# A change to a kernel

A Trainium2 kernel in raw Bass. Each change is traced through the code before it is run; then its result is given, and at the end why.

## The inputs

From the reference program:

~~~python
D_MODEL = 1024
BATCH = 1
SEQ = 256
DEPTH = 2
POOL_WINDOWS = (2, 4, 8, 16)
POOL_GROUPS = len(POOL_WINDOWS)
POOL_GROUP_DIM = D_MODEL // POOL_GROUPS
POOL_WIDTH = POOL_GROUPS * POOL_GROUP_DIM
ATTN_GROUPS = ((128, 1), (512, 4), (2048, 16))
HEADS_PER_GROUP = 4
N_HEADS = HEADS_PER_GROUP * len(ATTN_GROUPS)
HEAD_DIM = D_MODEL // 8
ATTN_WIDTH = N_HEADS * HEAD_DIM
ATTN_OUT = HEADS_PER_GROUP * HEAD_DIM
Q_BLOCK = 64
NEG_INF = -1e30
N_BUCKETS = 32
MAX_DISTANCE = 1024
D_FF = ((8 * D_MODEL // 3 + 255) // 256) * 256
CONV_WIDTH = 3
EPS = 1e-6
SPLITS = [int(s) for s in np.cumsum([POOL_WIDTH, ATTN_WIDTH, ATTN_WIDTH, ATTN_WIDTH, D_MODEL])]
IN_WIDTH = POOL_WIDTH + 3 * ATTN_WIDTH + 2 * D_MODEL
DEPTH_2 = 1
GRID_W = 64
CTX_LEN = 256
HEAD_DIM_2 = D_MODEL // 16
A_HEADS = 4
B_HEADS = 4
C_HEADS = 8
A_WIDTH = A_HEADS * HEAD_DIM_2
B_WIDTH = B_HEADS * HEAD_DIM_2
C_WIDTH = C_HEADS * HEAD_DIM_2
MIX_WIDTH = A_WIDTH + B_WIDTH + C_WIDTH
HGRN_CHUNK = 16
def setup_inputs(seed=0):
    out = dict(first_inputs(seed))
    for name, value in second_inputs(seed + 1).items():
        if name != "x":
            out[name + "_2"] = value
    return out
def setup_inputs(seed=0):
    import zlib
    import numpy as np
    out = dict(_drawn_inputs(seed))
    spreads = {}
    factors = {'pool_scale': 3.872,
     'norm1': 3.139,
     'conv_b': 17.528,
     'rel_bias': 2.947,
     'norm1_gain_2': 7.641,
     'norm2_gain_2': 36.6,
     'b_ada_2': 2.704,
     'hgrn_gn_gain_2': 64.0,
     'rwkv_w_up_2': 32.208,
     'rwkv_a0_2': 8.0,
     'rwkv_kk_scale_2': 64.0,
     'rwkv_k_a_2': 8.0,
     'rwkv_ln_gain_2': 64.0,
     'rwkv_ln_bias_2': 64.0,
     'na_q_gain_2': 64.0,
     'na_k_gain_2': 64.0,
     'na_rpb_2': 64.0,
     'b_router_group_2': 51.848,
     'b_router_expert_2': 64.0,
     'norm2': 5.626,
     'ctx_2': 3.043,
     'c_ctx_2': 4.304,
     'rwkv_w0_2': 8.0}
    for name, (base, spread) in spreads.items():
        noise = np.random.default_rng([zlib.crc32(name.encode()), seed]).standard_normal(out[name].shape)
        drawn = base * np.exp(spread * noise) if base else spread * noise
        out[name] = jnp.asarray(drawn.astype(out[name].dtype))
    for name, factor in factors.items():
        out[name] = (out[name] * factor).astype(out[name].dtype)
    return out
~~~

## The kernel

This version passes the check below. Parts that the changes do not touch are left out, as marked.

~~~python
from contextlib import ExitStack
import numpy as np
import concourse.bass as bass
from concourse import mybir
F32 = mybir.dt.float32
U32 = mybir.dt.uint32
ALU = mybir.AluOpType
ACT = mybir.ActivationFunctionType
AX_X = mybir.AxisListType.X
P = 128
D = 1024
KT = D // P
S = 256
# ... lines 14 to 18 left out
BLOCK = 4096
# ... lines 20 to 29 left out
AW = N_HEADS * HD
# ... lines 31 to 40 left out
    jobs = [("x1", j, "dve") for j in range(4)]
# ... lines 42 to 119 left out
def first_constants():
    hot = np.zeros((N_BUCKETS + 1, NG, 512), np.float32)
    for g, (window, dilation) in enumerate(GROUPS):
# ... lines 123 to 126 left out
        for i, x in enumerate(d.tolist()):
# ... lines 128 to 131 left out
    for g, w in enumerate(POOL_WINDOWS):
# ... lines 133 to 138 left out
CTX = 256
T2 = S + CTX
# ... lines 141 to 153 left out
CH = 64
NCH = T2 // CH
# ... lines 156 to 165 left out
    VEC2[_name] = (_r, _n)
    _r += _n
N_VEC2 = _r
# ... lines 169 to 175 stand in the diff
AREAS2 = (48, 6832, 17664, 23744, 27840)
IN_CHANNELS = {("aq", 0): (0, (0, P)), ("ff", 0): (2, (0,)), ("ff", 1): (2, (P,)), ("fb", 0): (3, (0,)), ("fb", 1): (3, (P,)),
               ("cq", 0): (5, (0, P)), ("cq", 1): (6, (0, P)), ("ck", 0): (7, (0,)), ("ck", 1): (7, (P,)),
# ... lines 179 to 187 left out
SPLIT_BEHIND = {("aq", 0): 3, ("ag", 0): 4, ("ff", 1): 5, ("fb", 1): 6, ("ai", 1): 7, ("cq", 0): 8, ("ck", 0): 9, ("ck", 1): 10,
                ("cv", 1): 11, ("b", 0): 13, ("b", 2): 14, ("b", 4): 15}
def step_chunks(i):
# ... lines 191 to 202 stand in the diff
def mixer_steps():
    steps = [("proj", job) for job in (("aq", 0), ("ag", 0), ("ff", 0), ("ff", 1), ("fb", 0), ("fb", 1), ("ai", 0), ("ai", 1),
                                       ("cq", 0), ("cq", 1))]
    steps += [("carry", 0), ("diag", 0)]
    beside = [("ck", j) for j in range(4)] + [("cv", j) for j in range(3)]
# ... lines 208 to 216 stand in the diff
        if step == "proj" and g in SPLIT_BEHIND:
            with_splits.append(("split", SPLIT_BEHIND[g]))
            if g == ("fb", 1):
                with_splits.append(("carry_in", 0))
        if step == "hsum":
            with_splits.append(("split", 12))
    steps = with_splits
    i = 0
    for n, group_step in enumerate(GROUP_STEPS):
        steps.append(("group", group_step))
        if group_step in PREPARE:
# ... lines 228 to 233 stand in the diff
    assert i == NA_STEPS
# ... lines 235 to 243 stand in the diff
        return [("wz", g, "act"), ("az", g, "act")]
    if stage == "products":
        return [("LH", g, "act"), ("LT", g, "act"), ("L1", g, "act"), ("tk", g, "act"), ("ta", g, "act"), ("tkk", g, "act"),
                ("M2T", g, "dve"), ("NN", g, "dve")]
    if stage == "G":
        return [("W2", g, "act"), ("G", g, "act")]
    if stage == "H":
        return [("HN", g, "act"), ("H", g, "act"), ("PH", g, "dve")]
    if stage == "Psi":
        return [("PS", g, "act"), ("GT", g, "act")]
    n = int(stage[-1])
    if stage[0] == "M":
# ... lines 256 to 259 left out
def second_plan():
    jobs = [("vec", 0, "dve")]
    jobs += [("xc", j, "dve") for j in range(4)] + [("xl", j, "dve") for j in range(4)]
    for step, g in MIXER_STEPS:
        if step == "proj":
            jobs.append(g + ("dve" if g[0] == "b" else "act",))
# ... lines 266 to 272 left out
            jobs += [("cross", j, "act") for j in range(2)]
        elif step == "hsum":
            jobs += [("ho", t, "act") for t in range(2)]
# ... lines 276 to 282 stand in the diff
            jobs += [("kn", j, "dve") for j in range(2)]
        elif step == "vtok":
            jobs += [("vt", j, "act") for j in range(2)] + [("vh", 0, "act")]
        elif step == "near":
# ... lines 287 to 289 left out
            elif part_of == 1 and p:
                jobs.append(("no", p - 1, "dve"))
            elif part_of == 5:
                jobs += [("nt", 2 * p + i, "act") for i in range(2)]
        elif step == "group":
            jobs += group_jobs(*g)
    jobs.append(("mt", 0, "act"))
# ... lines 297 to 306 left out
JOB2 = {(name, j): n for n, (name, j, _) in enumerate(JOBS2)}
# ... lines 308 to 311 left out
def taken_order():
    order = list(EMPTIED_ORDER)
    for p in range(NA_PAIRS):
        late = ("ns", 2 * p + 1, "dve")
        order.remove(late)
        at = MIXER_STEPS.index(("near", NA_PARTS * p + 1))
        behind = [job for step, g in MIXER_STEPS[:at] if step == "group" for job in group_jobs(*g)]
# ... lines 319 to 323 left out
QUADS = ("vt", "ta", "tkk", "LT", "L1", "M2T", "T1", "XU", "W2", "G", "H", "PH", "PS")
def second_banks():
    order = [job[:2] for job in EMPTIED_ORDER if job[0] != "wout"]
    for j, after in enumerate((("st", 4), ("st", 5), ("y", 0), ("y", 0))):
        order.insert(order.index(after) + 1 + (j == 3), ("wout", j))
    bank, earlier, n = {}, {}, 0
    emptied_at = {job[:2]: at for at, job in enumerate(taken_order())}
    last, taken_at = [None] * 8, [-1] * 8
    tail = False
    for job in order:
        own = 1
        if job == ("mt", 0):
# ... lines 336 to 344 left out
        elif job[0] in QUADS:
# ... lines 346 to 400 left out
class Area:
    pass
# ... lines 403 to 410 left out
def build(nc, d, out):
    ctx = ExitStack()
    with ctx:
# ... lines 414 to 423 left out
        wring = sb("wring", [P, SLOTS, BLOCK])
# ... lines 425 to 427 left out
        ident = sb("ident", [P, P])
# ... lines 429 to 447 left out
        at = [0]
        def part(*shape):
            n = int(np.prod(shape))
            v = R[:, at[0]:at[0] + n]
            at[0] += n
            if len(shape) == 1:
                return v
            names = "abcd"[:len(shape)]
            return v.rearrange(f"p ({' '.join(names)}) -> p {' '.join(names)}", **dict(zip(names, shape)))
# ... lines 457 to 470 left out
        vtok = part(ST, AW)
# ... lines 472 to 485 left out
        at[0] = logit_at
# ... lines 487 to 591 left out
        at[0] = 0
# ... lines 593 to 616 left out
        st = part(80)
# ... lines 618 to 622 left out
        pB_r, pB_k, pB_v = part(2, S), part(2, T2), part(2, T2)
        ctxb = R[:, at[0] - 2 * S - 4 * T2:at[0] - 2 * S - 4 * T2 + ST * D].rearrange("p (t n) -> p t n", t=ST)
        pB_w, pB_a, pB_g = part(T2), part(T2), part(S)
# ... lines 626 to 628 left out
        assert x_area <= mark and x_area - 896 - 7 * RPB_C >= x_area - 2 * S - 4 * T2 - 2 * T2 - S + ST * D
        mixflat = mixtok[:, :, :].rearrange("p t n -> p (t n)")
        normf, vrows = mixflat[:, 0:D], mixflat[:, D:D + P]
        cq, ck, cv = part(4, S), part(4, T2), part(4, 512)
# ... lines 633 to 637 left out
        spread_of = attn_c[0:8, P + 2 * S + 78:P + 2 * S + 78 + 4 * P]
# ... lines 639 to 642 left out
        fF, kF, fB, kB = part(2, T2), part(2, T2), part(2, T2), part(2, T2)
# ... lines 644 to 647 left out
        hT = part(KT, T2)
# ... lines 649 to 653 left out
        assert at[0] <= R_SIZE - BLOCK, at[0]
        assert (e_area, route_area, f_area, n_area - KT * T2, n_area) == AREAS2, (e_area, route_area, f_area, n_area - KT * T2, n_area)
        def raw2(n, ring):
            o, width = (n % 2) * (BLOCK // 2), IN2[n][1]
# ... lines 658 to 663 left out
        nL = mixtok[:, :, A_W:A_W + T2]
# ... lines 665 to 667 left out
        ring_at = [2 * BLOCK]
        def ring_part(*shape):
            n = int(np.prod(shape))
            v = wring[:, :, :].rearrange("p s n -> p (s n)")[:, ring_at[0]:ring_at[0] + n]
            ring_at[0] += n
            if len(shape) == 1:
                return v
            names = "abcd"[:len(shape)]
            return v.rearrange(f"p ({' '.join(names)}) -> p {' '.join(names)}", **dict(zip(names, shape)))
        XS, XP = ring_part(2, S), ring_part(2, S)
        Qd, Kd = ring_part(2, 2, S), ring_part(2, 2, S)
        Ksum = ring_part(2, S)
        AT, ATx = ring_part(2, ST, 2, P), ring_part(2, 2, 2, P)
        kcT, hst = ring_part(2, ST, A_W), ring_part(2, 2, P)
        assert ring_at[0] <= SLOTS * BLOCK
# ... lines 683 to 703 stand in the diff
        kk_sq = (ring_part(T2), ring_part(T2))
# ... lines 705 to 714 stand in the diff
        at[0] = R_SIZE - BLOCK
        ahead = [Area(), Area()]
        w = ahead[0]
        w.sw, w.aa, w.cc, w.tmp1, w.kap, w.kh, w.alp = part(T2), part(T2), part(T2), part(T2), part(T2), part(T2), part(T2)
        w.tmp2, w.dend = part(S), st[:, 32:40]
        w = ahead[1]
        w.tmp2, w.dend = part(S), st[:, 0:8]
        assert at[0] <= R_SIZE
        w.sw, w.aa, w.cc, w.tmp1 = (states[:, 2 * i:2 * i + 2, :, :].rearrange("p a g t -> p (a g t)") for i in range(4))
        w.kap, w.kh, w.alp = (x.rearrange("p c t -> p (c t)") for x in (Psi[:, 2, :, :], Psi[:, 3, :, :], PhiT[:, 2, :, :]))
        def inputs_of(g):
            return (work if g < 2 else ahead)[g % 2]
        at[0] = x_area
        yb, ysq, nSA, bo, gg = part(8, 64), part(8, 64), part(4, LCH, 64), part(8), part(8, 64)
        assert at[0] <= r_area
        at[0] = route_area
# ... lines 731 to 740 left out
        ring_more = [R[:, R_SIZE - (i + 1) * BLOCK:R_SIZE - i * BLOCK] for i in range(more)]
        assert at[0] <= R_SIZE - (more - 1) * BLOCK, (at[0], "router")
        h2T = part(KT, S)
        assert at[0] <= x_area
        at[0] = turn_area
# ... lines 746 to 755 left out
        assert at[0] <= R_SIZE - more * BLOCK, (at[0], "experts")
# ... lines 757 to 760 left out
        full2, moe_full, moe_used = sem("full2"), sem("moe_full"), sem("moe_used")
# ... lines 762 to 770 left out
        dve_emptied2 = sem("dve_emptied2")
# ... lines 772 to 789 left out
        def wait_emptied2(eng, job):
            who, n = EMPTIED2[job]
            eng.wait_ge(act_emptied2 if who == "act" else dve_emptied2, n)
# ... lines 793 to 816 left out
        def mod_col(c, part_of, k):
            m = VEC2["mod"][0] + 16 * c + 8 * part_of + k
            return cols2[:, m:m + 1]
# ... lines 820 to 828 stand in the diff
        @block.sync
        def _(sp):
            def source(l, name, j):
# ... lines 832 to 1049 left out
        def _(pe):
# ... lines 1051 to 1064 left out
            def keep_clock(b, left, right, n):
                for _ in range(n):
                    pe.matmul(b, left, right, start=True, stop=True)
# ... lines 1068 to 1080 left out
            for l in range(DEPTH):
# ... lines 1082 to 1212 left out
                for i in range(N_DOWN):
                    if l == DEPTH - 1 and i == 3:
                        wait_emptied(pe, l, ("up", FT - 1))
                        pe.wait_ge(vec_in, 16 * N_VEC2_DMA)
                        pe.transpose(bank2("vec", 0)[:, 0:N_VEC2], vrows[0:N_VEC2, :], ident[0:N_VEC2, 0:N_VEC2]).then_inc(full2, 1)
# ... lines 1218 to 1233 left out
            def fill(name, j):
                n = JOB2[(name, j)]
                assert n == done2[0], (name, j, JOBS2[done2[0]])
                done2[0] += 1
                return open_bank(name, j)
            def open_bank(name, j):
                for job in EARLIER2[(name, j)]:
                    wait_emptied2(pe, job)
                return pair2(name, j) if name in QUADS else bank2(name, j)
# ... lines 1243 to 1274 left out
            def turn4(name, j, src):
                b = fill(name, j)
                for kk_ in range(2):
                    for t in range(ST):
                        mm = pe.transpose(b[:, kk_ * S + t * P:kk_ * S + t * P + P], src(2 * j + kk_, t), ident[:, :])
# ... lines 1280 to 1288 left out
            def to_parity(b, lhs, rhs):
                for n in range(NCH // 2):
# ... lines 1291 to 1296 left out
            def to_heads(b, *terms):
                for n in range(NCH // 2):
                    for i, (lhs, rhs) in enumerate(terms):
# ... lines 1300 to 1312 left out
            def level(name, j, parts):
                b = [fill(name, j + par) for par in range(2)]
                for i, (q_of, k_of, pr, ts, tq) in enumerate(parts):
# ... lines 1316 to 1321 left out
            idn = lambda q, c: ident[q, q]
# ... lines 1323 to 1325 left out
            every, lat = range(NCH), range(LCH)
            def group_step(stage, g):
                dr, pr = g // 2, g % 2
                w, x = work[pr], inputs_of(g)
                if stage == "gates":
                    q = slice(64 * dr, 64 * dr + 64)
                    b = fill("wz", g)
                    pe.matmul(b[:, :], wup[q, pr * P:(pr + 1) * P], pB_w[q, :], start=True, stop=True).then_inc(full2, 1)
# ... lines 1334 to 1341 stand in the diff
                    b = fill("LT", g)
                    to_parity(b, ck_(x.alp), ck_(x.kap)).then_inc(full2, 1)
                    b = fill("L1", g)
                    to_parity(b, ck_(x.kap), ck_(x.alp)).then_inc(full2, 1)
                    b = fill("tk", g)
                    heads64(b, every, ck_(x.kap), idn, out=by_halves).then_inc(full2, 1)
                    for name, src in (("ta", x.alp), ("tkk", x.kh)):
# ... lines 1349 to 1351 left out
                    to_parity(b, ck_(x.kh), ck_(x.kap)).then_inc(full2, 1)
                    b = fill("NN", g)
                    rg = rh[:, g, :]
                    heads64(b, lat, ck_(x.alp), ck_(rg))
                    heads64(b, lat, ck_(x.kh), ck_(rg), out=lambda c: c + LCH).then_inc(full2, 1)
                elif stage == "G":
# ... lines 1358 to 1362 left out
                    to_parity(b, hh_(w.XT), hh_(w.kapt)).then_inc(full2, 1)
                elif stage == "H":
# ... lines 1365 to 1371 left out
                    to_heads(b, (w.G, w.alpt)).then_inc(full2, 1)
                elif stage == "Psi":
                    wait_emptied2(pe, ("H", g))
                    b = fill("PS", g)
                    to_heads(b, (w.kht, vtk[:, pr, :, :]), (w.alpt, w.Hfull)).then_inc(full2, 1)
                    b = fill("GT", g)
                    heads64(b, lat, hh_(w.kapt), hh_(w.XT)).then_inc(full2, 1)
                elif stage[0] == "M":
                    n = int(stage[-1])
# ... lines 1381 to 1385 left out
                    to_heads(b, (w.LT, w.X)).then_inc(full2, 1)
                else:
                    n = int(stage[-1])
# ... lines 1389 to 1423 left out
            for step, g in MIXER_STEPS:
                if step == "proj":
                    project(*g)
                elif step == "carry":
                    pe.wait_ge(kc_ready, 2)
                    for dr in range(2):
                        b = fill("kcT", dr)
                        for t in range(ST):
                            for pr in range(2):
                                mm = pe.transpose(b[:, t * A_W + pr * P:t * A_W + (pr + 1) * P],
                                                  Kd[:, dr, pr, t * P:(t + 1) * P], ident[:, :])
# ... lines 1435 to 1475 left out
                elif step == "qsum":
                    pe.wait_ge(late_in, 32)
                    pe.wait_ge(nsq_ready, 2)
                    for j, (src, width) in enumerate(((nrot, S), (nsq, T2))):
                        b = fill("qs", j)
                        for i in range(4):
                            mm = pe.matmul(b[0:8, 0:width], halves[:, 6 - 2 * i:14 - 2 * i], src[:, i, :], start=i == 0, stop=i == 3)
                        mm.then_inc(full2, 1)
# ... lines 1484 to 1498 stand in the diff
                        pe.wait_ge(late_in, 64)
                    src = (cq, cq, ck, ck)[g]
                    b = fill("rope", g)
# ... lines 1502 to 1504 left out
                elif step == "knorm":
                    pe.wait_ge(kksq_ready, 1)
                    for pr in range(2):
# ... lines 1508 to 1514 stand in the diff
                    b = fill("vh", 0)
                    for pr in range(2):
                        mm = heads64(b, lat, lambda q, c: pB_v[q, pr, 64 * c:64 * c + 64], idn, out=lambda c: LCH * pr + c)
# ... lines 1518 to 1524 stand in the diff
                    group_step(*g)
            pe.wait_ge(mixa_ready, 1)
            turn4("mt", 0, lambda k, t: mixtok[:, t, k * P:(k + 1) * P])
# ... lines 1528 to 1532 left out
            def gate_out():
                pe.wait_ge(th_ready, 2)
                b = fill("gg", 0)
                for pr in range(2):
                    for c in lat:
                        for hd in range(2):
                            q = slice(64 * hd, 64 * hd + 64)
                            o = 64 * (LCH * pr + c)
                            mm = pe.matmul(b[q, o:o + 64], pB_g[:, 64 * c:64 * c + 64],
                                           gup[:, (2 * pr + hd) * 64:(2 * pr + hd) * 64 + 64], start=True, stop=True)
                mm.then_inc(full2, 1)
            def bonus():
                pe.wait_ge(bonus_in, 1)
                b = fill("bon", 0)
                for pr in range(2):
                    for c in lat:
                        for hd in range(2):
                            q = slice(64 * hd, 64 * hd + 64)
                            o = LCH * pr + c
                            mm = pe.matmul(b[q, o:o + 1], ksum[q, pr, 64 * c:64 * c + 64], ones_blk[q, 64 * hd:64 * hd + 1],
                                           start=True, stop=True)
                mm.then_inc(full2, 1)
            def y_out(b, pr, first):
                for c in lat:
                    for hd in range(2):
                        q = slice(64 * hd, 64 * hd + 64)
                        o = b[q, 64 * (LCH * pr + c):64 * (LCH * pr + c) + 64]
                        for dr in range(2):
# ... lines 1561 to 1565 left out
                            else:
                                pe.matmul(o, rh[q, g, 64 * c:64 * c + 64], states[q, i, g, :], start=False, stop=False,
# ... lines 1568 to 1571 left out
            for i in range(1, 7):
# ... lines 1573 to 1583 left out
                elif i == 3:
                    y_bank = open_bank("y", 0)
                    y_out(y_bank, 0, True)
                elif i == 4:
                    wait_emptied2(pe, ("mt", 0))
# ... lines 1589 to 1739 left out
        def _(act_eng):
            a = act_eng
            a.dma_start(ident[:, :], d["c_ident"]).then_inc(ident_in, 16)
# ... lines 1743 to 1934 left out
            def take(job, dst, func=ACT.Copy, scale=1.0, n=512, split=None):
                b = full_bank(job)
                if job[0] in QUADS:
                    dst = dst.rearrange("p (b n) t -> p b (n t)", b=2)
                else:
                    b = b[:, 0:n]
                    if split:
                        b = b.rearrange("p (c s) -> p c s", c=split)
                a.activation(dst, b, func, scale=scale).then_inc(act_emptied2, 1)
# ... lines 1944 to 1948 left out
            def project(name, j):
                if name == "aq":
                    take((name, j), aq[:, :, :], split=2)
# ... lines 1952 to 1956 left out
                elif name == "ai":
                    take((name, j), ai[:, 2 * j:2 * j + 2, :], split=2)
                elif name == "ag":
                    take((name, j), ag[:, :, :], ACT.Silu, split=2)
                elif name == "cq":
                    take((name, j), cq[:, 2 * j:2 * j + 2, :], split=2)
                elif name == "cv":
                    t, c = 2 * (j % 2), slice((j // 2) * 256, (j // 2 + 1) * 256)
                    take((name, j), cv[:, t:t + 2, c], split=2)
# ... lines 1966 to 1970 left out
                else:
                    take((name, j), ck[:, j, :])
            def near(i):
# ... lines 1974 to 1985 left out
                elif part_of == 5:
                    for hd in range(2):
                        if p and hd == 0:
                            wait_full2(a, ("no", p - 1))
                        take(("nt", 2 * p + hd), nPT[:, hd, :, :], split=4)
            def exponentials(g, second):
                x = inputs_of(g)
                a.wait_ge(exp_in, 2 * g + 1 + second)
                if second:
                    a.activation(x.kap, x.kap, ACT.Exp, scale=-DECAY).then_inc(exp_out, 1)
                else:
                    c = VEC2["rwkv_k_a_2"][0] + g % 2
                    a.activation(x.tmp1, x.aa, ACT.Identity, scale=cols2[:, c:c + 1], bias=kam[:, g % 2:g % 2 + 1])
                    a.activation(x.tmp2[:, 0:S], x.cc[:, 0:S], ACT.Exp, scale=-DECAY)
                    a.activation(x.alp, x.cc, ACT.Exp, scale=DECAY)
                    a.activation(x.dend, x.cc[:, (CH - 1 if g < 2 else 0)::CH], ACT.Exp, scale=-DECAY).then_inc(exp_out, 1)
            def group_step(stage, g):
                dr, pr = g // 2, g % 2
                w = work[pr]
                if stage == "gates":
                    x = inputs_of(g)
                    for name, dst, vec in (("wz", x.sw, "rwkv_w0_2"), ("az", x.aa, "rwkv_a0_2")):
                        c = VEC2[vec][0] + g
                        b = full_bank((name, g))
                        a.activation(dst, b, ACT.Sigmoid, bias=cols2[:, c:c + 1]).then_inc(act_emptied2, 1)
# ... lines 2011 to 2019 stand in the diff
                    take(("L1", g), w.X[:, :, :], scale=-1.0)
                    take(("tk", g), w.kapt[:, :, :], split=NCH)
                    take(("ta", g), w.alpt[:, :, :])
                    take(("tkk", g), w.kht[:, :, :])
                elif stage == "G":
                    take(("W2", g), w.W2[:, :, :], split=NCH)
                    take(("G", g), w.G[:, :, :], split=NCH)
                elif stage == "H":
                    take(("HN", g), Hn[:, g, :, :], n=S, scale=-1.0, split=LCH)
                    take(("H", g), w.Hfull[:, :, :], scale=-1.0)
                elif stage == "Psi":
                    take(("PS", g), Psi[:, g, :, :], split=NCH)
                    take(("GT", g), GT[:, g, :, :], n=S, split=LCH)
                elif stage[0] == "M":
                    take(("T1", 8 * g + int(stage[-1])), w.T1[:, :, :], split=NCH)
            for step, g in MIXER_STEPS:
                if step == "proj":
# ... lines 2037 to 2042 left out
                elif step == "carry":
                    for j in range(2):
                        take(("kcT", j), kcT[:, j, :, :], split=2)
# ... lines 2046 to 2057 left out
                elif step == "cross":
                    for j in range(2):
                        take(("cross", j), ATx[:, j, :, :, :].rearrange("p d r s -> p (d r) s"), split=4)
                elif step == "hsum":
                    for t in range(2):
                        take(("ho", t), ho[:, t, :], n=A_W)
# ... lines 2064 to 2066 left out
                    a.activation(nrot[:, :, :], cq[:, :, :], ACT.Square).then_inc(nsq_ready, 1)
                    a.activation(nsq[:, :, :], ck[:, :, :], ACT.Square).then_inc(nsq_ready, 1)
# ... lines 2069 to 2071 left out
                elif step == "qsum":
                    wait_emptied2(a, ("qs", 1))
                    a.activation(nst[0:8, :, :], nst[0:8, :, :], ACT.Sqrt).then_inc(nroot_ready, 1)
                elif step == "knorm":
                    a.wait_ge(kn_ready, 1)
                    a.activation(kk_sq[0], kk_sq[0], ACT.Sqrt)
                    a.activation(kk_sq[1], kk_sq[1], ACT.Sqrt).then_inc(kroot_ready, 1)
                elif step == "vtok":
                    for pr in range(2):
# ... lines 2081 to 2087 stand in the diff
                elif step == "group":
                    group_step(*g)
                elif step == "prepare" and g[1] in (1, 2):
                    exponentials(g[0], g[1] - 1)
            take(("mt", 0), mixT[:, 0:2, :], split=2)
            take(("gg", 0), gg[:, :, :], split=8)
            take(("bon", 0), bo, n=8)
            take(("y", 0), yb[:, :, :], split=8)
# ... lines 2096 to 2100 left out
            take(("bT", 0), mixT[:, 2:4, :], split=2)
            a.dma_start(moe_c, d["c2_moe"][:, 0:2 * P + S // SLOTS_E]).then_inc(moe_c_in, 16)
            a.dma_start(slot_no, d["c2_moe"][:, 2 * P + S // SLOTS_E:]).then_inc(moe_c_in, 16)
            for j in range(4):
# ... lines 2105 to 2109 left out
                take(("hx", j), h2T[:, 4 * half:4 * half + 4, t * P:(t + 1) * P], split=4)
# ... lines 2111 to 2142 left out
        def _(v):
# ... lines 2144 to 2481 left out
            def near_logits(p, hd):
# ... lines 2483 to 2491 left out
                v.tensor_scalar(L[:, S:T2], b[:, S:T2], H2 ** -0.5, None, ALU.mult).then_inc(dve_emptied2, 1)
# ... lines 2493 to 2507 left out
            def mask(m, dr, n=NCH):
                return rw_mask[:, 2 * dr + m:2 * dr + m + 1, :].broadcast_to([P, n, 64])
            def merge(n, dr):
                return rw_merge[:, 6 * dr + n:6 * dr + n + 1, :].broadcast_to([P, NCH, 64])
            def merge4(n, dr):
                return rw_merge[:, 6 * dr + n:6 * dr + n + 1, :].unsqueeze(1).broadcast_to([P, 2, NCH // 2, 64])
            def mask4(m, dr):
                return rw_mask[:, 2 * dr + m:2 * dr + m + 1, :].unsqueeze(1).broadcast_to([P, 2, NCH // 2, 64])
# ... lines 2516 to 2522 left out
            idb = id64.unsqueeze(1).broadcast_to([P, NCH, 64])
            def prepare(g, piece):
                dr, pr, x = g // 2, g % 2, inputs_of(g)
                if piece == 0:
                    wait_emptied2(v, ("az", g))
                    rm = reset[:, dr, :]
                    if dr == 0:
                        v.tensor_tensor_scan(x.cc, rm, x.sw, 0.0, ALU.mult, ALU.add).then_inc(exp_in, 1)
                    else:
                        v.tensor_tensor_scan(x.cc[:, ::-1], rm[:, ::-1], x.sw[:, ::-1], 0.0, ALU.mult, ALU.add)\
                            .then_inc(exp_in, 1)
                    v.wait_ge(exp_in, 2 * g + 1)
                elif piece == 1:
                    v.tensor_tensor(x.kap, x.cc, x.sw, ALU.subtract).then_inc(exp_in, 1)
                elif piece == 2:
                    v.wait_ge(exp_out, 2 * g + 1)
                    chain(v.tensor_tensor(x.tmp1, x.tmp1, pB_k[:, pr, :], ALU.mult))
                    chain(v.tensor_tensor(x.aa, x.aa, kunit[:, pr, :], ALU.mult))
                elif piece == 3:
                    if dr == 0:
                        chain(v.tensor_copy(ksum[:, pr, :], x.tmp1[:, 0:S]))
                    else:
                        chain(v.tensor_tensor(ksum[:, pr, :], ksum[:, pr, :], x.tmp1[:, 0:S], ALU.add))
                    chain(v.tensor_tensor(x.kh, x.tmp1, x.alp, ALU.mult))
                    chain(v.tensor_tensor(x.alp, x.aa, x.alp, ALU.mult))
                elif piece == 4:
                    chain(v.tensor_tensor(rh[:, g, :], pB_r[:, pr, :], x.tmp2[:, 0:S], ALU.mult))
                    v.wait_ge(exp_out, 2 * g + 2)
                    chain(v.tensor_tensor(x.kap, x.kap, kunit[:, pr, :], ALU.mult))
                else:
                    v.tensor_tensor(work[pr].ends, idb, x.dend.unsqueeze(2).broadcast_to([P, NCH, 64]), ALU.mult)\
                        .then_inc(group_ready, 1)
# ... lines 2555 to 2571 stand in the diff
                    v.copy_predicated(w.X[:, :, :], merge(0, 1 - dr), idb).then_inc(inverse_begun, 1)
                    v.tensor_tensor(h4(w.M2T), b4(("M2T", g)), mask4(0, dr), ALU.mult).then_inc(dve_emptied2, 1)
                    if g == 0:
# ... lines 2575 to 2577 left out
                elif stage == "H":
# ... lines 2579 to 2581 left out
                elif stage[0] == "X":
                    n = int(stage[-1])
# ... lines 2584 to 2586 left out
            for step, g in MIXER_STEPS:
                if step == "proj" and g[0] == "b":
# ... lines 2589 to 2591 left out
                elif step == "carry_in":
# ... lines 2593 to 2599 left out
                    for pr in range(2):
                        chain(v.tensor_tensor_scan(XS[:, pr, 0:CTX - 1][:, ::-1], fF[:, pr, S + 1:T2][:, ::-1],
                                                   zeros[:, 0:CTX - 1], 1.0, ALU.mult, ALU.add))
                        chain(v.tensor_tensor_scan(XP[:, pr, 1:CTX], fB[:, pr, S:T2 - 1], zeros[:, 0:CTX - 1], 1.0,
                                                   ALU.mult, ALU.add))
                    v.tensor_tensor(Kd[:, 0, :, :], kF[:, :, S:T2], XS[:, :, :], ALU.mult).then_inc(kc_ready, 1)
                    v.tensor_tensor(Kd[:, 1, :, :], kB[:, :, S:T2], XP[:, :, :], ALU.mult).then_inc(kc_ready, 1)
# ... lines 2607 to 2645 left out
                elif step == "qsum":
                    for j, dst in enumerate((nst[0:8, 0, :], nst[0:8, 1:3, :].rearrange("p a s -> p (a s)"))):
# ... lines 2648 to 2650 left out
                    v.reciprocal(nst[0:8, :, :], nst[0:8, :, :]).then_inc(nrec_ready, 1)
                elif step == "ksq":
                    for pr in range(2):
                        chain(v.tensor_scalar(kunit[:, pr, :], pB_k[:, pr, :], col("rwkv_kk_scale_2", pr), None, ALU.mult))
                        ins = v.tensor_tensor(kk_sq[pr], kunit[:, pr, :], kunit[:, pr, :], ALU.mult)
                        if pr == 0:
# ... lines 2657 to 2667 stand in the diff
                    b = full_bank(("rope", g)).rearrange("p (i s) -> p i s", i=2)
                    if g == 0:
                        v.wait_ge(late_in, 64)
# ... lines 2671 to 2673 left out
                    wait_emptied2(v, ("rope", g))
                    if g == 3:
                        v.memset(st[:, 63:64], 0.0).then_inc(qk_turned, 1)
                elif step == "knorm":
# ... lines 2678 to 2681 left out
                elif step == "kunit":
# ... lines 2683 to 2685 left out
                    chain(v.tensor_tensor(kunit[:, g, :], kunit[:, g, :], t_, ALU.mult))
                elif step == "early":
# ... lines 2688 to 2700 left out
                elif step == "group":
                    group_step(*g)
                elif step == "prepare":
                    prepare(*g)
            v.wait_ge(rc_ready, 1)
            for pr in range(2):
                chain(v.scalar_tensor_tensor(ksum[:, pr, :], ksum[:, pr, :], col("rwkv_r_k_2", pr), pB_r[:, pr, :],
# ... lines 2708 to 2973 left out
~~~

## The check

Each version is built for the chip and then run in the instruction-level simulator with its race detector on. The run must end, and the outputs must be finite and agree with the reference within bounds. A version can fail by a data race, a semaphore race, a deadlock, NaN or inf, wrong values, a read of memory that it has not written, or a refusal by the build. The simulator fills memory that was never written with NaN and refuses most reads of bytes that still belong to an earlier tile. The race detector takes semaphore waits and drains, with what follows from them, as order. Queue order serves between TensorE's matmuls and transposes, except in the row-tile case below; on another engine it does not order a compute instruction's write after an earlier compute instruction's read, whatever the distance. It also counts as data races, when nothing orders them, two engines on one PSUM bank and 32-partition quadrant, reads included; two matmuls from different row tiles of one tiling mode into one bank and quadrant; and two Pool instructions in which different Q7 cores both read or both write the same 16 partitions, the cores being counted from each operand's start partition. A wait on an engine's compute instruction covers its earlier compute instructions. Most reads of SBUF or PSUM bytes last written under another tensor's name are refused, padding included.

## Change 1, to the kernel above

~~~diff
--- before.py
+++ after.py
@@ -169,7 +169,7 @@
 N_VEC2_DMA = 17
 BACK = (4, 7, 2, 3)
 IN2 = [(0, 256), (1024, 256), (256, 256), (512, 256), (768, 256), (2432, 256), (2688, 256), (2944, 256), (3200, 256),
-       (3456, 256), (3712, 256), (1280, 256), (1536, 256), (1792, 256), (2048, 256), (2304, 128)]
+       (3456, 256), (3712, 256), (1280, 256), (1536, 256), (2048, 256), (1792, 256), (2304, 128)]
 BLOCKS2 = [("w_out_2", 512 * j, 512) for j in range(2)]
 N_BASE_DMA, N_EARLY_DMA, N_MOD_DMA = 13, 3, 2
 EXPERT_ORDER = (4, 2, 3, 5, 6, 7, 8, 0, 9, 1, 10, 11)
@@ -191,12 +191,11 @@
     f = (4 + i) if i < 4 else i - 4
     b = (7 - i) if i < 4 else 7 - i
     return f, b
-GROUP_STAGES = ("gates", "products", "MX1", "XMX1", "MX2", "XMX2", "MX3", "XMX3", "MX4", "XMX4", "MX5", "XMX5",
+GROUP_STAGES = ("products", "MX1", "XMX1", "MX2", "XMX2", "MX3", "XMX3", "MX4", "XMX4", "MX5", "XMX5",
                 "G", "H", "Psi")
-GROUP_STEPS = [("gates", g) for g in range(4)]
-GROUP_STEPS += [(stage, 2 * dr + pr) for dr in range(2) for stage in GROUP_STAGES[1:] for pr in range(2)]
+GROUP_STEPS = [(stage, 2 * dr + pr) for dr in range(2) for stage in GROUP_STAGES for pr in range(2)]
 PREP_PIECES = 5
-PREPARE = {(stage, 1): (2 + n // PREP_PIECES, n % PREP_PIECES) for n, stage in enumerate(GROUP_STAGES[2:12])}
+PREPARE = {(stage, 1): (2 + n // PREP_PIECES, n % PREP_PIECES) for n, stage in enumerate(GROUP_STAGES[1:11])}
 assert len(PREPARE) == 2 * PREP_PIECES
 PREPARE[("Psi", 0)] = (2, PREP_PIECES)
 PREPARE[("Psi", 1)] = (3, PREP_PIECES)
@@ -208,9 +207,13 @@
     for n in range(len(LEVELS)):
         steps += [("level", n), ("proj", beside[n])]
     steps += [("cross", 0), ("proj", ("cv", 3)), ("hsum", 0), ("proj", ("b", 0)), ("hout", 0)]
-    steps += [("proj", ("b", 1)), ("qsum", 0), ("proj", ("b", 2)), ("ksq", 0), ("proj", ("b", 3)), ("early", 0), ("proj", ("b", 4)),
-              ("qnorm", 0), ("knorm", 0), ("kunit", 0), ("kunit", 1), ("proj", ("b", 5)), ("rope", 0), ("rope", 1), ("vtok", 0),
-              ("proj", ("b", 6)), ("tanh", 0), ("proj", ("b", 7)), ("bstart", 0)]
+    steps += [("proj", ("b", 1)), ("qsum", 0), ("proj", ("b", 2)), ("ksq", 0), ("proj", ("b", 3)), ("early", 0), ("qnorm", 0),
+              ("proj", ("b", 4)), ("tanh", 0), ("qnorm", 1), ("knorm", 0), ("kunit", 0), ("kunit", 1), ("proj", ("b", 5)),
+              ("bstart", 0), ("group", ("gates", 0)), ("group", ("gates", 1))]
+    steps += [("prepare", at) for at in ((0, 0), (0, 1), (1, 0), (0, 2), (1, 1), (0, 3), (0, 4), (0, 5))]
+    steps += [("proj", ("b", 6)), ("qnorm", 2), ("proj", ("b", 7))]
+    steps += [("prepare", (1, piece)) for piece in (2, 3, 4, 5)]
+    steps += [("group", ("gates", 2)), ("group", ("gates", 3))]
     with_splits = []
     for step, g in steps:
         with_splits.append((step, g))
@@ -228,6 +231,8 @@
             steps.append(("prepare", PREPARE[group_step]))
         if n in ROPES_AT:
             steps.append(("rope", ROPES_AT[n]))
+        if group_step == ("MX2", 1):
+            steps.append(("vtok", 0))
         for _ in range(NEAR_AT[n]):
             steps.append(("near", i))
             i += 1
@@ -235,9 +240,8 @@
     return steps
 NA_PAIRS, NA_PARTS = 8, 6
 NA_STEPS = NA_PAIRS * NA_PARTS + 2
-ROPES_AT = {5: 2, 7: 3}
-NEAR_AT = [int(8 <= n < 32 and n % 2 == 1) if n < 32 else 1 + int(n % 3 == 0) for n in range(len(GROUP_STEPS))]
-NEAR_AT[-4:] = [2, 2, 2, NA_STEPS - 6 - sum(NEAR_AT[:-4])]
+ROPES_AT = {2: 0, 4: 1, 6: 2, 8: 3}
+NEAR_AT = [int(n > 8 and n % 2 == 1) if n < 28 else 1 + int(n % 5 in (0, 3)) for n in range(len(GROUP_STEPS))]
 MIXER_STEPS = mixer_steps()
 def group_jobs(stage, g):
     if stage == "gates":
@@ -276,7 +280,7 @@
         elif step == "qsum":
             jobs += [("qs", j, "dve") for j in range(2)]
         elif step == "qnorm":
-            jobs += [("qn", j, "dve") for j in range(6)]
+            jobs += [("qn", 2 * g + j, "dve") for j in range(2)]
         elif step == "rope":
             jobs.append(("rope", g, "dve"))
         elif step == "knorm":
@@ -683,21 +687,23 @@
         IP, IS = fF[:, :, 0:S], fB[:, :, 0:S]
         ring_at[0] = 2 * BLOCK
         nsq, nrot, nst = ring_part(4, T2), ring_part(4, S), ring_part(3, S)
-        def group_area(take, decay_end):
-            w = Area()
-            w.sw, w.aa, w.cc, w.tmp1, w.tmp2 = take(T2), take(T2), take(T2), take(T2), take(T2)
-            w.kap, w.alp, w.kh = take(T2), take(T2), take(T2)
-            w.LT, w.mt = take(NCH, 64), take(T2)
-            w.kapt, w.alpt, w.kht = take(NCH, 64), take(NCH, 64), take(NCH, 64)
+        work_end = ring_at[0]
+        work = [Area(), Area()]
+        for i, w in enumerate(work):
+            ring_at[0] = 2 * i * BLOCK
+            w.sw, w.aa, w.cc, w.tmp1, w.tmp2 = ring_part(T2), ring_part(T2), ring_part(T2), ring_part(T2), ring_part(T2)
+            w.kap, w.alp, w.kh = ring_part(T2), ring_part(T2), ring_part(T2)
+            w.dend = st[:, 40 + 8 * i:48 + 8 * i]
+        ring_at[0] = BLOCK
+        for w in work:
+            w.LT, w.alpt, w.kht, w.mt = ring_part(NCH, 64), ring_part(NCH, 64), ring_part(NCH, 64), ring_part(T2)
+        ring_at[0] = 3 * BLOCK
+        for w in work:
+            w.kapt = ring_part(NCH, 64)
             w.X, w.XT, w.T1, w.M2T, w.Hfull = (x.rearrange("p (c t) -> p c t", t=64)
                                                for x in (w.mt, w.cc, w.tmp2, w.sw, w.tmp1))
             w.G, w.W2 = w.T1, w.X
             w.ends = w.aa.rearrange("p (c t) -> p c t", t=64)
-            w.dend = decay_end
-            return w
-        work_end = ring_at[0]
-        ring_at[0] = 0
-        work = [group_area(ring_part, st[:, 40:48]), group_area(ring_part, st[:, 48:56])]
         assert ring_at[0] >= work_end
         kunit = ring_part(2, T2)
         nPT = ring_part(2, 4, P)
@@ -705,10 +711,10 @@
         assert ring_at[0] <= SLOTS * BLOCK
         at[0] = r_area
         NN = part(4, 2, LCH, 64)
+        rh = part(4, S)
+        ksum = part(2, S)
         GT = part(4, LCH, 64)
         vtk = part(2, NCH, 64)
-        rh = part(4, S)
-        ksum = part(2, S)
         PhiT, Psi = part(4, NCH, 64), part(4, NCH, 64)
         states = part(NCH, 4, 64)
         assert at[0] <= n_area
@@ -820,9 +826,13 @@
         def shift_parts(j):
             if j == 0:
                 return [(pB_r[:, 0, :], 0, S, 0), (pB_r[:, 1, :], S, S, 1)]
+            if j < 3:
+                return [(pB_k[:, j - 1, :], 0, T2, 1 + j)]
             if j < 5:
-                return [((pB_k, pB_v)[(j - 1) // 2][:, (j - 1) % 2, :], 0, T2, 1 + j)]
-            return [((pB_w, pB_a, pB_g)[j - 5], 0, (T2, T2, S)[j - 5], 1 + j)]
+                return [((pB_w, pB_a)[j - 3], 0, T2, 3 + j)]
+            if j < 7:
+                return [(pB_v[:, j - 5, :], 0, T2, j - 1)]
+            return [(pB_g, 0, S, 8)]
         def w2(half):
             return wring[:, half, :].rearrange("p (k n) -> p k n", k=KT)
         block = ctx.enter_context(nc.Block())
@@ -1334,8 +1344,6 @@
                     b = fill("az", g)
                     pe.matmul(b[:, :], aup[q, pr * P:(pr + 1) * P], pB_a[q, :], start=True, stop=True).then_inc(full2, 1)
                 elif stage == "products":
-                    if g == 0:
-                        keep_clock(open_bank("LH", 0)[:, :], ident[:, :], h[:, 0, 0:512], 6)
                     pe.wait_ge(group_ready, g + 1)
                     b = fill("LH", g)
                     heads64(b, every, ck_(x.alp), ck_(x.kap), out=by_halves).then_inc(full2, 1)
@@ -1484,15 +1492,16 @@
                 elif step == "qnorm":
                     pe.wait_ge(nrec_ready, 1)
                     for j in range(2):
-                        b = fill("qn", j)
-                        for i in range(2):
-                            c = (2 * j + i) * P
-                            mm = pe.matmul(b[:, i * S:(i + 1) * S], spread_of[:, c:c + P], nst[0:8, 0, :], start=True, stop=True)
+                        b = fill("qn", 2 * g + j)
+                        if g == 0:
+                            for i in range(2):
+                                c = (2 * j + i) * P
+                                mm = pe.matmul(b[:, i * S:(i + 1) * S], spread_of[:, c:c + P], nst[0:8, 0, :], start=True, stop=True)
+                        else:
+                            c = (2 * g - 2 + j) * P
+                            mm = pe.matmul(b[:, :], spread_of[:, c:c + P], nst[0:8, 1:3, :].rearrange("p a s -> p (a s)"),
+                                           start=True, stop=True)
                         mm.then_inc(full2, 1)
-                    for j in range(4):
-                        b = fill("qn", 2 + j)
-                        pe.matmul(b[:, :], spread_of[:, j * P:(j + 1) * P], nst[0:8, 1:3, :].rearrange("p a s -> p (a s)"),
-                                  start=True, stop=True).then_inc(full2, 1)
                 elif step == "rope":
                     if g == 0:
                         wait_emptied2(pe, ("qn", 5))
@@ -1508,7 +1517,7 @@
                         b = fill("kn", pr)
                         pe.matmul(b[:, :], ones_blk, kk_sq[pr], start=True, stop=True).then_inc(full2, 1)
                 elif step == "vtok":
-                    wait_emptied2(pe, ("b", 4))
+                    wait_emptied2(pe, ("b", 6))
                     for pr in range(2):
                         b = fill("vt", pr)
                         to_parity(b, lambda q, c: pB_v[q, pr, 64 * c:64 * c + 64], idn).then_inc(full2, 1)
@@ -1518,7 +1527,7 @@
                     mm.then_inc(full2, 1)
                 elif step == "bstart":
                     pe.wait_ge(th_ready, 1)
-                    wait_emptied2(pe, ("b", 6))
+                    wait_emptied2(pe, ("b", 4))
                 elif step == "near":
                     near(g)
                 elif step == "group":
@@ -2011,9 +2020,6 @@
                     if g == 3:
                         wait_emptied2(a, ("b", 7))
                         a.activation(pB_g, pB_g, ACT.Sigmoid).then_inc(th_ready, 1)
-                        for i in range(2):
-                            exponentials(i, 0)
-                            exponentials(i, 1)
                 elif stage == "products":
                     take(("LH", g), w.XT[:, :, :], scale=-1.0, split=NCH)
                     take(("LT", g), w.LT[:, :, :], scale=-1.0)
@@ -2081,7 +2087,7 @@
                         take(("vt", pr), vtk[:, pr, :, :])
                     take(("vh", 0), vtkh.rearrange("p r c t -> p (r c t)"))
                 elif step == "tanh":
-                    wait_emptied2(a, ("b", 5))
+                    wait_emptied2(a, ("b", 3))
                     a.activation(pB_w, pB_w, ACT.Tanh).then_inc(th_ready, 1)
                 elif step == "near":
                     near(g)
@@ -2555,17 +2561,7 @@
             def group_step(stage, g):
                 dr, pr = g // 2, g % 2
                 w = work[pr]
-                if stage == "gates":
-                    if g == 1:
-                        for piece in (0, 1):
-                            prepare(0, piece)
-                        for piece in (0, 1):
-                            prepare(1, piece)
-                        for piece in (2, 3, 4, 5):
-                            prepare(0, piece)
-                        for piece in (2, 3, 4, 5):
-                            prepare(1, piece)
-                elif stage == "products":
+                if stage == "products":
                     wait_emptied2(v, ("LH", g))
                     v.copy_predicated(w.XT[:, :, :], merge(0, dr), idb).then_inc(inverse_begun, 1)
                     wait_emptied2(v, ("L1", g))
@@ -2657,11 +2653,11 @@
                             chain(ins)
                     ins.then_inc(kksq_ready, 1)
                 elif step == "qnorm":
-                    for j in range(6):
+                    for j in (2 * g, 2 * g + 1):
                         x = cq[:, 2 * j:2 * j + 2, :].rearrange("p a s -> p (a s)") if j < 2 else ck[:, j - 2, :]
                         v.scalar_tensor_tensor(x, x, col("na_q_gain_2" if j < 2 else "na_k_gain_2", 0), full_bank(("qn", j)),
                                                ALU.mult, ALU.mult).then_inc(dve_emptied2, 1)
-                    wait_emptied2(v, ("qn", 5))
+                    wait_emptied2(v, ("qn", 2 * g + 1))
                 elif step == "rope":
                     x = (cq, cq, ck, ck)[g][:, 2 * (g % 2):2 * (g % 2) + 2, 0:S]
                     tr = nPT[:, 0, :, :].rearrange("p k s -> p (k s)").rearrange("p (i s) -> p i s", i=2)
~~~

### Trace

1. Hunks in order.
   - IN2: entries 13 and 14 swap, so the 2048 columns come at index 13 and the 1792 columns at 14.
   - GROUP_STAGES and GROUP_STEPS: the gates leave them. PREPARE slices `[1:11]`.
   - mixer_steps: `qnorm` splits in three, `tanh` and `bstart` move earlier. Gates 0 and 1 and the pieces of groups 0 and 1 go before `("proj", ("b", 6))`.
   - `vtok` moves to MX2 of group 1. ROPES_AT and NEAR_AT change.
   - second_plan: two `qn` jobs per `qnorm`.
   - Ring layout: the `work` areas are placed anew in `wring`. `rh` and `ksum` move ahead of `GT` in R.
   - shift_parts: new order r, k, w/a, v, g.
   - PE: `keep_clock` is dropped, `qnorm` goes by g, and the waits of `vtok` and `bstart` change.
   - ACT: `exponentials` for groups 0 and 1 leave gates 3, and `tanh` waits for b 3.
   - DVE: the gates branch of group_step goes, and `qnorm` goes by g.

2. Counts of the schedule. GROUP_STAGES now has 14 entries, so GROUP_STEPS has 2 * 14 * 2 = 56. NEAR_AT for n < 28 gives a one at the odd n from 9 to 27, which is 10. For n 28 to 55 it gives 28, plus one at 28, 30, 33, 35, 38, 40, 43, 45, 48, 50, 53, 55, which is 12. The total is 50, and NA_STEPS is 8 * 6 + 2 = 50. `assert i == NA_STEPS` holds. `GROUP_STAGES[1:11]` is MX1 to XMX5, ten keys, so the PREPARE assert holds as well.

3. Projection order. After the swap, index 13 carries columns 2048 and index 14 carries 1792. shift_parts sends j 3 and 4 to `pB_w`, `pB_a`, j 5 and 6 to `pB_v[:, 0]` and `pB_v[:, 1]`, and j 7 to `pB_g`. The shift vector indices stay with their tensors: `3 + j` gives 6 and 7 for w and a, and `j - 1` gives 4 and 5 for v. The two reorderings agree. `tanh` waits for b 3 (w), `bstart` for b 4 (a), `vtok` for b 6 (last v). These match.

4. Does the exponential handshake deadlock? DVE order is (0,0), (0,1), (1,0), (0,2), (1,1), (0,3), (0,4), (0,5). `exp_in` goes 1, 2, 3, 4 at (0,0), (0,1), (1,0), (1,1). ACT acts on `g[1] in (1, 2)`: at (0,1) it waits for 1, at (0,2) for 2, at (1,1) for 3, at (1,2) for 4. `exp_out` reaches 1 and 2, which DVE pieces (0,2) and (0,4) wait for, then 3 and 4 for group 1. No cycle appears. `group_ready` reaches 1 at (0,5) and 2 at (1,5), as PE wants in `products`.

5. `qnorm` jobs: g = 0, 1, 2 give qn 0-1, 2-3, 4-5. PE chunk `(2 * g - 2 + j) * P` gives chunks 0, 1 and then 2, 3, as the old `j * P` did. DVE reads the same names. The shape of the result is unchanged.

6. Ring placement, in fp32 elements. `ring_at[0] = 2 * BLOCK` is 8192.
   - `nsq` (4 * 512) is 8192 to 10240, `nrot` (4 * 256) is 10240 to 11264, and `nst` (3 * 256) is 11264 to 12032. `nst[0:8, 1:3, :]` is 11520 to 12032.
   - Area 0 starts at 0. Area 1 starts at `2 * i * BLOCK` = 8192: sw 8192, aa 8704, cc 9216, tmp1 9728, tmp2 10240, kap 10752, alp 11264 to 11776, kh 11776 to 12288.
   - The LT group fills 4096 to 8192, and the two `kapt` end at 13312. So `assert ring_at[0] >= work_end` holds with 13312 against 12032, and `kunit` stays at 13312.

7. Who still reads `nst` when area 1 comes alive? The steps after `bstart` are gates 0, gates 1, the pieces (0,0), (0,1), (1,0), (0,2), (1,1), (0,3), (0,4), (0,5), then b 6 and then `("qnorm", 2)`. At `("prepare", (1, 1))` ACT runs `exponentials(1, 0)`, whose line is `a.activation(x.alp, x.cc, ACT.Exp, scale=DECAY)`. For g = 1, `inputs_of` returns `work[1]`, so 11264 to 11776 is written on all 128 partitions. At `qnorm` 2 PE reads `nst[0:8, 1:3, :]` at 11520 to 12032 for qn 4 and 5. The shared range is 11520 to 11776 on partitions 0 to 7, which is the whole of `nst` row 1.

8. Does anything order that read before the write? ACT waits only for `exp_in` 3. DVE raises it at piece (1,0) after `wait_emptied2(v, ("az", 1))`, and DVE itself comes to qn 4 only after b 6. PE's `pe.wait_ge(nrec_ready, 1)` concerns the earlier `v.reciprocal`. No wait on ACT's path asks for qn 4 or 5. The opposite order is no better: it would hand PE exponentials in place of the reciprocal norms. The engines are independent streams that meet only at semaphores, as the Trainium skill's architecture page states. The suspicion becomes a finding: an ACT write and a PE read of the same SBUF bytes, unordered in the safe direction.

9. Earlier users of area 1. `nsq` and `nrot` are read in `qsum`, long before gates 1. The `sw` and `aa` written by gates 1 lie over `nsq`, whose last reader is PE in `qsum`, which ACT's gates follow through `full_bank`. That place closes.

10. Area 0 and the weights. `w2(half)` is `wring[:, half, :]`, so slot 0 is 0 to 4096 and all of it can hold weights. Splits 14 and 15 go behind b 2 and b 4 and feed the last projections, b 6 and b 7 among them, while gates 0 writes `work[0].sw` at 0 to 512 first. If split n goes to half n % 2, b 6 reads slot 0 after that write. The split and `project` lines are left out, so this is a likely second collision rather than a proven one.

11. `rh` and `ksum` in R: `NN` takes 2048 elements, so `rh` is at r_area + 2048 and `ksum` at r_area + 3072, ending at + 3584. Group 0's part of them is written while b 6 and b 7 still need their source. The lines that fix `r_area` are left out, so nothing is concluded. `dend` at columns 40 to 56 of `st` fits its 80.

12. Weighing. No deadlock or build refusal shows in the counts. The overlap of `work[1].alp` with `nst[.., 1, ..]` rests on printed lines and exists on every schedule. It would also damage the values of qn 4 and 5, but the detector should report the unordered pair first. The likely weight overlap in slot 0 would be of the same kind. The forecast is a data race.

Verdict before the run: it fails with a data race (chance of passing: 4 in 100).

### Result

The version failed with a data race.

~~~text
RaceCondition: Single-core race (core 0)
WRITE(wring) without proper synchronization with prior op READ(wring) which is PE instruction #7930, but this WRITE is only synchronized with PE instructions through #7904.
Prior Instruction I-9442 :  PE Matmult wait:S[dve_emptied2]>=46 out=[dt.float32@ps_s_set+512:[[1024, 128], [1, 512]]] in=[dt.float32@wring_set+11520:[[16384, 8], [1, 512]], dt.float32@R_set+16894:[[36360, 8], [1, 128]]] start_tensor_calc=True stop_tensor_calc=True tile_size=(32, 128) tile_position=(0, 0)  update:S[full2]++1
Current Instruction I-14065 : ACT Activation out=[dt.float32@wring_set+11264:[[16384, 128], [1, 512]]] in=[dt.float32@wring_set+9216:[[16384, 128], [1, 512]], 0, 0.6065306597126334, 0] func=ActivationFunctionType.Exp 
~~~

## Trying a fix

Steps 7 and 8 found this fault. PE #7930 reads `wring` at 11520, width 512, `nst[0:8, 1:3, :]`, for the last `qnorm`. ACT I-14065 writes `work[1].alp` at 11264, width 512, and is synchronized with PE only through #7904.

~~~diff
--- before.py
+++ after.py
@@ -210,7 +210,7 @@
     steps += [("proj", ("b", 1)), ("qsum", 0), ("proj", ("b", 2)), ("ksq", 0), ("proj", ("b", 3)), ("early", 0), ("qnorm", 0),
               ("proj", ("b", 4)), ("tanh", 0), ("qnorm", 1), ("knorm", 0), ("kunit", 0), ("kunit", 1), ("proj", ("b", 5)),
-              ("bstart", 0), ("group", ("gates", 0)), ("group", ("gates", 1))]
+              ("qnorm", 2), ("bstart", 0), ("group", ("gates", 0)), ("group", ("gates", 1))]
     steps += [("prepare", at) for at in ((0, 0), (0, 1), (1, 0), (0, 2), (1, 1), (0, 3), (0, 4), (0, 5))]
-    steps += [("proj", ("b", 6)), ("qnorm", 2), ("proj", ("b", 7))]
+    steps += [("proj", ("b", 6)), ("proj", ("b", 7))]
     steps += [("prepare", (1, piece)) for piece in (2, 3, 4, 5)]
     steps += [("group", ("gates", 2)), ("group", ("gates", 3))]
~~~

DVE now takes qn 4 and 5 before piece (1,0), so the `exp_in` count of 3 that ACT awaits follows both PE reads. Every engine walks the same `MIXER_STEPS`, and the number of jobs before the first quad is unchanged, so bank pairing should hold. The remaining risk is a hidden collision of area 0 with the weights of b 6 in slot 0, or of early `rh` and `ksum` writes in R; both rest on left-out lines. Chance of passing: 66 in 100.

The patched version passed the check.

The run bears out the ordering: `alp` still overlies `nst`, but qn 4 and 5 now come before `exp_in` 3. The patch cures the fault in the simulator; the patched version was not run on a chip. It gives up the third `qnorm` between b 6 and b 7; moving `nst` clear of `alp` is another possible cure. "Every engine walks the same `MIXER_STEPS`" is printed for PE, ACT and DVE alone.

## Why change 1 failed

The deciding rule, in the message, is that the write must be synchronized with the prior read. Before the change one `qnorm` step held all six jobs. DVE took them, with `wait_emptied2(v, ("qn", 5))`, before it raised any `exp_in`, so ACT's wait covered the PE reads as well. The old layout also put `work[1].alp` at 9728 to 10240, clear of `nst`; the change both moved it onto `nst` and delayed the last reads.

A chip is exposed too: the Trainium skill's architecture page has engines meet only at semaphores and calls such access a real hazard. PE could read exponentials as reciprocals. No chip run is shown.

The trace in hindsight. Steps 6 to 8 decided it.

Step 10 is false in its finding, "a likely second collision": the patched version keeps `work[0]` at 0 and gates 0 before b 6, and no race is reported there. It rested on "If split n goes to half n % 2", a guess over left-out lines. Step 12 repeats it as "The likely weight overlap in slot 0".

Step 11 also hung on left-out lines for `r_area`. Its open doubt about `rh` and `ksum` is settled for the simulator, since the patched version leaves them in place and still writes group 0's part of them before b 6.

Step 1 is false where it puts "the pieces of groups 0 and 1" before `("proj", ("b", 6))`: in the diff, only pieces 0 and 1 of group 1 go there, and its pieces 2 to 5 follow `("proj", ("b", 7))`. Step 7 lists the order correctly, so the finding does not depend on it.

To carry over. When scratch areas are laid out anew, or a step that reads older scratch is delayed, compute every element range of both layouts. For each overlap, find the wait by which the new writer learns, directly or through another engine, that the last read of the older scratch has completed.
